# A change to a kernel

A Trainium2 kernel in Tile. Each change is traced through the code before it is run; then its result is given, and at the end why.

## The inputs

From the reference program:

~~~python
D_MODEL = 2048
BATCH = 1
SEQ = 256
DEPTH = 1
CTX_LEN = 256
GRID_W = 64
Q_BLOCK = 128
ROPE_THETA = 10000.0
EPS = 1e-6
ADA_CHUNKS = 6
A_HEADS = 16
A_KV_HEADS = 4
A_HEAD_DIM = 128
B_HEADS = 8
B_HEAD_DIM = 64
B_V_DIM = 2 * B_HEAD_DIM
A_Q = A_HEADS * A_HEAD_DIM
A_KV = A_KV_HEADS * A_HEAD_DIM
B_QK = B_HEADS * 2 * B_HEAD_DIM
B_V = B_HEADS * B_V_DIM
KV_WIDTH = 2 * A_KV + B_QK + B_V
IN_WIDTH = KV_WIDTH + A_Q + B_QK + 2 * D_MODEL
D_FF = -(-8 * D_MODEL // (3 * 256)) * 256
kernel_name = "hybrid_gqa_diffattn_prefix_dit_block"
_drawn_inputs = setup_inputs
def setup_inputs(seed: int = 0) -> dict:
    key = jax.random.key(seed)
    ks = jax.random.split(key, 24)
    f32 = jnp.float32
    L = DEPTH
    def w(k, shape, fan_in, s=1.0):
        return jax.random.normal(k, shape, f32) * (s * fan_in ** -0.5)
    def gain(k, shape):
        return 1.0 + 0.05 * jax.random.normal(k, shape, f32)
    return {
        'x': jax.random.normal(ks[0], (BATCH, SEQ, D_MODEL), f32),
        'c': jax.random.normal(ks[1], (BATCH, D_MODEL), f32),
        'ctx': jax.random.normal(ks[2], (BATCH, CTX_LEN, D_MODEL), f32),
        'c_ctx': jax.random.normal(ks[3], (D_MODEL,), f32),
        'w_ada': w(ks[4], (L, D_MODEL, ADA_CHUNKS * D_MODEL), D_MODEL, 0.5),
        'b_ada': 0.02 * jax.random.normal(ks[5], (L, ADA_CHUNKS * D_MODEL), f32),
        'norm1_g': gain(ks[6], (L, D_MODEL)),
        'w_in': w(ks[7], (L, D_MODEL, IN_WIDTH), D_MODEL),
        'q_norm_a': gain(ks[8], (L, A_HEAD_DIM)),
        'k_norm_a': gain(ks[9], (L, A_HEAD_DIM)),
        'q_norm_b': gain(ks[10], (L, B_HEAD_DIM)),
        'k_norm_b': gain(ks[11], (L, B_HEAD_DIM)),
        'lam_q1': 0.1 * jax.random.normal(ks[12], (L, B_HEAD_DIM), f32),
        'lam_k1': 0.1 * jax.random.normal(ks[13], (L, B_HEAD_DIM), f32),
        'lam_q2': 0.1 * jax.random.normal(ks[14], (L, B_HEAD_DIM), f32),
        'lam_k2': 0.1 * jax.random.normal(ks[15], (L, B_HEAD_DIM), f32),
        'subln_g': gain(ks[16], (L, B_V_DIM)),
        'w_br_a': w(ks[17], (L, A_Q, D_MODEL), A_Q),
        'w_br_b': w(ks[18], (L, B_V, D_MODEL), B_V),
        'w_out': w(ks[19], (L, D_MODEL, D_MODEL), D_MODEL),
        'norm2_g': gain(ks[20], (L, D_MODEL)),
        'w_ff_gate': w(ks[21], (L, D_MODEL, D_FF), D_MODEL),
        'w_ff_up': w(ks[22], (L, D_MODEL, D_FF), D_MODEL),
        'w_ff_down': w(ks[23], (L, D_FF, D_MODEL), D_FF),
    }
def setup_inputs(seed=0):
    import zlib
    import numpy as np
    out = dict(_drawn_inputs(seed))
    spreads = {}
    factors = {'norm1_g': 8.0,
     'q_norm_a': 8.0,
     'k_norm_a': 8.0,
     'q_norm_b': 8.0,
     'k_norm_b': 8.0,
     'lam_q1': 8.0,
     'lam_k1': 4.166,
     'lam_q2': 64.0,
     'lam_k2': 8.0,
     'subln_g': 7.505,
     'norm2_g': 3.681}
    for name, (base, spread) in spreads.items():
        noise = np.random.default_rng([zlib.crc32(name.encode()), seed]).standard_normal(out[name].shape)
        drawn = base * np.exp(spread * noise) if base else spread * noise
        out[name] = __import__('jax').numpy.asarray(drawn.astype(out[name].dtype))
    for name, factor in factors.items():
        out[name] = (out[name] * factor).astype(out[name].dtype)
    return out
~~~

## The kernel

This version passes the check below. Parts that the changes do not touch are left out, as marked.

~~~python
import math
from contextlib import ExitStack
import numpy as np
import concourse.bass as bass
import concourse.tile as tile
from concourse import mybir
from concourse._compat import with_exitstack
from concourse.masks import make_identity
F32 = mybir.dt.float32
F32R = mybir.dt.float32r
AF = mybir.ActivationFunctionType
ALU = mybir.AluOpType
AX = mybir.AxisListType
P = 128
D = 2048
NKT = D // P
SEQ = 256
CTX = 256
GRID_W = 64
ROPE_THETA = 10000.0
EPS = 1e-6
AH, AKV, AD = 16, 4, 128
BH, BD, BV = 8, 64, 128
KVW = 3072
# ... lines 25 to 28 left out
DFF = 5632
LAM_INIT = 0.8 - 0.6 * math.exp(-0.3 * 0)
CG = 512
WK = 2
WRAW = 7
BIG = 15
WHI = 3
WLO = 3
TURN = 3
TURN2 = 5
STEPS = ((0, 1), (1, 1), (2, 2), (4, 4), (8, 4), (12, 4))
@with_exitstack
def hybrid_block(ctx: ExitStack, tc: tile.TileContext, t: dict, out: bass.AP):
    nc = tc.nc
    big = ctx.enter_context(tc.tile_pool(name="big", bufs=BIG))
    wp = ctx.enter_context(tc.tile_pool(name="wp", bufs=3))
    tab = ctx.enter_context(tc.tile_pool(name="tab", bufs=1))
    scr = ctx.enter_context(tc.tile_pool(name="scr", bufs=2))
    sm = ctx.enter_context(tc.tile_pool(name="sm", bufs=4))
    dram = ctx.enter_context(tc.tile_pool(name="dram", bufs=1, space=bass.MemoryType.DRAM))
    psum = ctx.enter_context(tc.tile_pool(name="psum", bufs=2, space=bass.MemoryType.PSUM))
    def big_tile(name, dt=F32):
        return big.tile([P, 2048], dt, tag="big", name=name)
    def mm_ps(name="mm"):
        return psum.tile([P, CG], F32, tag="mm", bufs=4, name=name)
    def tp_ps(name="tp"):
        return psum.tile([P, CG], F32, tag="tp", bufs=2, name=name)
    def s_ps(name="s"):
        return psum.tile([P, CG], F32, tag="s", bufs=2, name=name)
    def scratch(name, n=CG, dt=F32, tag="scr", bufs=3):
        return scr.tile([P, n], dt, tag=tag, bufs=bufs, name=name)
    def small(name, n):
        return sm.tile([P, n], F32, tag=f"sm{n}", name=name)
    ident = tab.tile([P, P], F32, name="ident")
    make_identity(nc, ident)
    neghalf = tab.tile([P, 8], F32, name="neghalf")
    nc.gpsimd.memset(neghalf, -0.5)
    ones = tab.tile([P, 32], F32, name="ones")
# ... lines 67 to 69 left out
    head = scratch("head", P)[0:80, :]
# ... lines 71 to 73 left out
    sums = tab.tile([P, 24], F32, name="sums")
    ssq, r_tok = sums[:, 0:20].rearrange("p (i q) -> p i q", i=4), sums[:, 20:24]
    nc.gpsimd.memset(sums, EPS)
    tok_in = [big_tile(f"tok{q}").rearrange("p (i c) -> p i c", i=4) for q in range(4)]
    def load_tokens(src, i):
        for q in range(4):
            nc.sync.dma_start(out=tok_in[q][:, i, :], in_=src[0, i % 2 * P:(i % 2 + 1) * P, q * CG:(q + 1) * CG])
# ... lines 81 to 84 left out
    vt = tab.tile([P, 80], F32, name="vt")
# ... lines 86 to 89 left out
    last_pow = []
    def rstd_of(ss, n, dim, name, by=1.0):
        r = small(name, n)
        nc.vector.tensor_scalar(out=r, in0=ss, scalar1=by / dim, scalar2=EPS * by, op0=ALU.mult, op1=ALU.add)
        last_pow.append(nc.gpsimd.tensor_tensor(out=r, in0=r, in1=neghalf[:, 0:n], op=ALU.pow))
        return r
# ... lines 96 to 106 left out
        last_pow.append(nc.gpsimd.tensor_tensor(out=r, in0=r, in1=neghalf[:, 0:1], op=ALU.pow))
        return r
    def row_scale(i, r):
        xt = tok_in[0][:, i, 0:P]
        nc.vector.tensor_scalar(out=xt, in0=xt, scalar1=r, scalar2=None, op0=ALU.mult)
    r_of = []
    def spread_rstd():
        r_all = big_tile("r_all")[:, 0:4 * P].rearrange("p (i c) -> p i c", i=4)
        r_of.append(r_all)
        diag = scratch("diag")
        nc.vector.tensor_tensor(out=diag.rearrange("p (i c) -> p i c", i=4), in0=ident.unsqueeze(1).to_broadcast([P, 4, P]),
                                in1=r_tok.unsqueeze(2).to_broadcast([P, 4, P]), op=ALU.mult)
        ps = tp_ps("r_all")
        for g in range(4):
            nc.tensor.matmul(ps[32 * g:32 * g + 32, :], lhsT=ones, rhs=diag, start=True, stop=True)
        nc.scalar.copy(out=r_all, in_=ps.rearrange("p (i c) -> p i c", i=4))
    tok_t = {}
    def load_turned(q):
        tok_t[q] = big_tile(f"tok_t{q}").rearrange("p (i k c) -> p i k c", i=4, c=P)
        k0 = 1 if q == 0 else 0
        for i, nm in ((2, "x_t"), (0, "ctx_t")):
            nc.sync.dma_start(out=tok_t[q][:, i:i + 2, k0:], in_=t[nm][q].rearrange("p i (k c) -> p i k c", c=P)[:, :, k0:])
    def small_loads():
        kept = tab.tile([P, BV + AD + BD], F32, name="kept")
        nc.sync.dma_start(out=kept, in_=t["kept"].partition_broadcast(P).rearrange("p l d -> p (l d)"))
        used = scratch("used", 4 * BD + AD + BD, tag="p", bufs=4)
        nc.sync.dma_start(out=used, in_=t["used"].partition_broadcast(P).rearrange("p l d -> p (l d)"))
        turns_in = scratch("cs", 2 * AD + 2 * BD, tag="p", bufs=4)
        nc.sync.dma_start(out=turns_in, in_=t["rope"])
        lamv = used[:, 0:4 * BD].rearrange("p (i c) -> p i c", i=4)
        gains = {"ka": kept[:, BV:BV + AD], "kb": kept[:, BV + AD:], "qa": used[:, 4 * BD:4 * BD + AD], "qb": used[:, 4 * BD + AD:]}
        cosin = {"a": turns_in[:, 0:2 * AD].rearrange("p (i w c) -> p i w c", i=2, w=2),
                 "b": turns_in[:, 2 * AD:].rearrange("p (i w c) -> p i w c", i=2, w=2)}
        return lamv, kept[:, 0:BV], gains, cosin
    rope = {}
    neglam = sums[:, 8:9]
    def tables():
        for br, hd in (("a", AD), ("b", BD)):
            half = hd // 2
            for qk in ("q", "k"):
                g, tb = gains[qk + br], tab.tile([P, 2, 2, hd], F32, name=f"rp_{qk}{br}")
                for i in range(2):
                    for w in range(2):
                        for h in range(2):
                            nc.gpsimd.tensor_tensor(out=tb[:, i, w, h * half:(h + 1) * half], in0=cosin[br][:, i, w, :],
                                                    in1=g[:, h * half:(h + 1) * half], op=ALU.mult)
                rope[qk + br] = tb
    def lambdas():
        nc.vector.tensor_scalar(out=gsub, in0=gsub, scalar1=1.0 - LAM_INIT, scalar2=None, op0=ALU.mult)
        nc.vector.tensor_tensor(out=lamv[:, 0:2, :], in0=lamv[:, 0:2, :], in1=lamv[:, 2:4, :], op=ALU.mult)
        lam = small("lam", 2)
        nc.vector.tensor_reduce(out=lam, in_=lamv[:, 0:2, :], axis=AX.X, op=ALU.add)
        nc.scalar.activation(out=lam, in_=lam, func=AF.Exp)
        nc.vector.tensor_tensor(out=neglam, in0=lam[:, 1:2], in1=lam[:, 0:1], op=ALU.subtract)
        nc.vector.tensor_scalar(out=neglam, in0=neglam, scalar1=-LAM_INIT, scalar2=None, op0=ALU.add)
    last_hi, last_lo = [], []
    def load_raw(r0, c0, n=2):
        raw = wp.tile([P, WK, CG], F32, tag="wraw", bufs=WRAW, name="wraw")
        nc.sync.dma_start(out=raw[:, 0:n], in_=w_in[r0:r0 + P, c0:c0 + n * CG].rearrange("p (k c) -> p k c", c=CG))
        return raw
    def load_pair(r0, c0):
        return split_w(load_raw(r0, c0), WK)
    def load_w(src, r0, c0, nk=WK, in_big=False):
        raw = wp.tile([P, WK, CG], F32, tag="wraw", bufs=WRAW, name="wraw")
        nc.sync.dma_start(out=raw[:, 0:nk], in_=src[r0:r0 + nk * P, c0:c0 + CG].rearrange("(k p) c -> p k c", p=P))
        return split_w(raw, nk, in_big)
    def split_w(raw, nk, in_big=False, by=None):
        if in_big:
            both = big_tile("wbig", F32R).rearrange("p (h k c) -> p h k c", h=2, c=CG)
            hi, lo = both[:, 0], both[:, 1]
        else:
            hi = wp.tile([P, WK, CG], F32R, tag="whi", bufs=WHI, name="whi")
            lo = wp.tile([P, WK, CG], F32R, tag="wlo", bufs=WLO, name="wlo")
        last_hi.append(nc.scalar.copy(out=hi[:, 0:nk], in_=raw[:, 0:nk]))
        last_lo.append((by or nc.vector).tensor_tensor(out=lo[:, 0:nk], in0=raw[:, 0:nk], in1=hi[:, 0:nk].bitcast(F32), op=ALU.subtract))
        return hi, lo
    def mm3(ps, ah, al, wh, wl, first, last, skip=False):
        nc.tensor.matmul(ps, lhsT=ah, rhs=wh, start=first, stop=False, skip_group_check=skip)
        nc.tensor.matmul(ps, lhsT=ah, rhs=wl, start=False, stop=False, skip_group_check=skip)
        return nc.tensor.matmul(ps, lhsT=al, rhs=wh, start=False, stop=last, skip_group_check=skip)
    def split(hi, lo, src):
        nc.scalar.copy(out=hi, in_=src)
        nc.vector.tensor_tensor(out=lo, in0=src, in1=hi.bitcast(F32), op=ALU.subtract)
    class Parts:
        def __init__(self, name, nkt):
            self.name, self.nkt, self.tiles = name, nkt, {}
        def tile4(self, g):
            if g not in self.tiles:
                self.tiles[g] = big_tile(f"{self.name}{g}", F32R).rearrange("p (h k c) -> p h k c", h=2, c=SEQ)
            return self.tiles[g]
        def at(self, kt, c0=0, n=SEQ):
            v = self.tile4(kt // 4)
            return v[:, 0, kt % 4, c0:c0 + n], v[:, 1, kt % 4, c0:c0 + n]
        def four(self, g, c0=0, n=SEQ):
            v = self.tile4(g)
            return v[:, 0, :, c0:c0 + n], v[:, 1, :, c0:c0 + n]
    w_in = t["w_in"][0]
    w_ada = t["w_ada"][0]
    xT = Parts("xT", NKT)
    acc = {}
    for nm, n in (("ka", 1), ("va", 1), ("kb", 2), ("vb", 2)):
        acc[nm] = [big_tile(f"{nm}{i}") for i in range(n)]
    kv_of = [("ka", 0), ("va", 0), ("kb", 0), ("kb", 1), ("vb", 0), ("vb", 1)]
    def ada_cond(k0, nk):
        ncol = nk * P
        kk = 2 * CG // ncol
        n0 = k0 * P * 2 * D // (P * 2 * CG)
        mod = []
        for part in range(2):
            aps = s_ps("ada")
            held = []
            for q in range(0, NKT, kk):
                wt = wp.tile([P, 2 * CG], F32, tag="wraw", bufs=WRAW, name="wada").rearrange("p (k c) -> p k c", c=ncol)
                nc.sync.dma_start(out=wt, in_=t["ada_t"][n0].rearrange("p (k c) -> p k c", c=ncol))
                n0 += 1
                held += [(q + j, wt[:, j, :]) for j in range(kk)]
                last = q + kk == NKT
                if len(held) < 4 * kk and not last:
                    continue
                for k, rhs in held:
# ... lines 227 to 251 left out
    cT_of = {}
    def modulated(k0, nk):
        shift, scale = cond_of[k0]
        cT = big_tile("cT", F32R).rearrange("p (h k c) -> p h k c", h=2, c=CTX)
# ... lines 256 to 272 left out
    def keep_busy(n):
        idle = mm_ps("idle")
        with tc.issue_after(last_pe[0].ins):
            for _ in range(n):
                nc.tensor.transpose(out=idle[:, 0:P], in_=ident, identity=ident)
    def mod_first(tok):
        k0, nk = steps[0]
        shift, scale = cond_of[k0]
        w, c0 = (0, (tok - 2) * P) if tok >= 2 else (1, tok * P)
# ... lines 282 to 287 left out
        hi, lo = [v[:, x, 0, c0:c0 + P] for x in range(2)]
# ... lines 289 to 291 left out
        last_first.append(nc.vector.tensor_tensor(out=lo, in0=hx, in1=hi.bitcast(F32), op=ALU.subtract))
        firsts[tok] = hi, lo
    def kv_first(tok, cgs):
        hi, lo = firsts[tok]
        ps = {cg: mm_ps() for cg in cgs}
        for cg in cgs:
# ... lines 298 to 300 left out
        for cg in cgs:
            last_pe[0] = nc.tensor.matmul(ps[cg], lhsT=lo, rhs=ws0[cg][0], start=False, stop=True)
        for cg in cgs:
# ... lines 304 to 309 left out
    paired = {}
    def kv_group(k0, nk, cg, first=False):
        nm, idx = kv_of[cg]
        toks = (2, 3, 0, 1)
        ps = {}
        for tok in toks:
            ps[tok] = mm_ps()
        by = 1 if first else WK
        order = [(j, tok) for jj in range(0, nk, by) for tok in toks for j in range(jj, min(jj + by, nk))]
        wt = {}
        for n, (j, tok) in enumerate(order):
            if j // WK not in wt:
                if nk > 1:
                    wt[j // WK] = load_w(w_in, (k0 + j) * P, cg * CG, WK)
                else:
                    if cg % 2 == 0:
                        two = load_pair(k0 * P, cg * CG) if cg else load_w(w_in, k0 * P, 0, 1)
                        paired.update({cg + x: [h[:, x:x + 1] for h in two] for x in range(2)})
                    wt[0] = paired[cg]
            wh, wl = wt[j // WK]
            if tok >= 2:
                ah, al = xT.at(k0 + j, (tok - 2) * P, P)
            else:
                s0 = max(k for k in cT_of if k <= k0 + j)
                ah, al = [cT_of[s0][:, x, k0 + j - s0, tok * P:(tok + 1) * P] for x in range(2)]
            mm3(ps[tok], ah, al, wh[:, j % WK], wl[:, j % WK], j == 0, j == nk - 1)
            if j == nk - 1:
                dst = acc[nm][idx][:, tok * CG:(tok + 1) * CG]
                if first:
                    nc.scalar.copy(out=dst, in_=ps[tok])
                else:
                    nc.vector.tensor_tensor(out=dst, in0=ps[tok], in1=dst, op=ALU.add)
            if (n + 1) % (4 if first else 8) == 0 and n + 1 < len(order):
                yield None
        yield None
    def ada_pieces(a, chunk):
        for kt, hf in [(kt, hf) for kt in range(NKT) for hf in range(2)]:
            wt = wp.tile([P, 1024], F32, tag="wraw", bufs=WRAW, name="wada2")
            nc.sync.dma_start(out=wt, in_=w_ada[kt * P:(kt + 1) * P, chunk * D + hf * 1024: chunk * D + (hf + 1) * 1024])
            dst = a[:, hf * 1024:(hf + 1) * 1024]
            yield None
            with tc.issue_after(last_lo[-1].ins):
                if kt == 0:
                    nc.vector.tensor_scalar(out=dst, in0=wt, scalar1=sc[:, 0, 0:1], scalar2=None, op0=ALU.mult)
                else:
                    nc.vector.scalar_tensor_tensor(out=dst, in0=wt, scalar=sc[:, 0, kt:kt + 1], in1=dst, op0=ALU.mult, op1=ALU.add)
    row_d = dram.tile([4, 4, CG], F32, name="row_d")
    def rows_of(src, name):
        r = scratch(name)
        for g in range(4):
            nc.gpsimd.dma_start(out=r[32 * g:32 * g + 32, :],
                                in_=src[:, g * CG:(g + 1) * CG].partition_broadcast(32).rearrange("p l d -> p (l d)"))
        return r
    def ada_row(a, chunk, i, gain=None):
        sb = rows_of(t["b_ada"][:, chunk * D:(chunk + 1) * D], "adac_sb")
        ps = s_ps("adac")
        for g in range(4):
            nc.tensor.matmul(ps[32 * g:32 * g + 32, :], lhsT=ones, rhs=a[:, g * CG:(g + 1) * CG], start=True, stop=True)
        nc.vector.tensor_tensor(out=sb, in0=ps, in1=sb, op=ALU.add)
        if gain is not None:
            gr = rows_of(gain, "adac_g")
            nc.vector.scalar_tensor_tensor(out=sb, in0=sb, scalar=1.0, in1=gr, op0=ALU.add, op1=ALU.mult)
        nc.gpsimd.dma_start(out=row_d[i], in_=sb.rearrange("(g m) c -> g m c", m=32)[:, 0, :])
    def ada_everywhere(name, i):
        a = big_tile(name)
        nc.gpsimd.dma_start(out=a, in_=row_d[i].rearrange("(l g) c -> l (g c)", l=1).partition_broadcast(P).rearrange("p l d -> p (l d)"))
        return a
    def norm_rope(src, br, qk, tok):
        hd = AD if br == "a" else BD
        nh = CG // hd
        half = hd // 2
        sq = scratch("sq", tag="sq", bufs=2)
        nc.scalar.activation(out=sq, in_=src, func=AF.Square)
        ss = small("ss", nh)
        nc.vector.tensor_reduce(out=ss, in_=sq.rearrange("p (h d) -> p h d", d=hd), axis=AX.X, op=ALU.add)
        r = rstd_of(ss, nh, hd, "rstd", hd if qk == "q" else 1.0)
        s3 = src.rearrange("p (h d) -> p h d", d=hd)
        o = scratch("nr", tag="nr", bufs=2)
        o3 = o.rearrange("p (h d) -> p h d", d=hd)
        if tok is None:
            nc.vector.tensor_tensor(out=o3, in0=s3, in1=gains["k" + br].unsqueeze(1).to_broadcast([P, nh, hd]), op=ALU.mult)
        else:
            tb = rope[qk + br]
            nc.vector.tensor_tensor(out=o3, in0=s3, in1=tb[:, tok, 0, :].unsqueeze(1).to_broadcast([P, nh, hd]), op=ALU.mult)
            b3 = sq.rearrange("p (h d) -> p h d", d=hd)
            nc.vector.tensor_tensor(out=b3, in0=s3, in1=tb[:, tok, 1, :].unsqueeze(1).to_broadcast([P, nh, hd]), op=ALU.mult)
            nc.vector.tensor_tensor(out=o3[:, :, 0:half], in0=o3[:, :, 0:half], in1=b3[:, :, half:hd], op=ALU.subtract)
            nc.vector.tensor_tensor(out=o3[:, :, half:hd], in0=o3[:, :, half:hd], in1=b3[:, :, 0:half], op=ALU.add)
        nc.vector.tensor_tensor(out=o3, in0=o3, in1=r.unsqueeze(2).to_broadcast([P, nh, hd]), op=ALU.mult)
        return o
    kT = {}
    def keys(br, idx):
        kT[br, idx] = [big_tile(f"k{br}T{idx}", F32R).rearrange("p (h k) -> p h k", h=4) for _ in range(2)]
        held = None
        for tok in (0, 1, 2, 3, None):
            if tok is not None:
                o = norm_rope(acc["k" + br][idx][:, tok * CG:(tok + 1) * CG], br, "k", None if tok < 2 else tok - 2)
            if held:
# ... lines 408 to 411 left out
                dst = [k[:, :, h_tok * P:(h_tok + 1) * P] for k in kT[br, idx]]
                src = tp.rearrange("p (h q) -> p h q", h=4)
                split(*dst, src)
            held = None if tok is None else (o, tok)
            yield None
    v_a = []
    def values_a():
        va = acc["va"][0]
        hi, lo = big_tile("vah", F32R), big_tile("val", F32R)
        v_a.extend(v.rearrange("p (t c) -> p t c", c=CG) for v in (hi, lo))
        for tok in range(4):
            sl = slice(tok * CG, (tok + 1) * CG)
            split(hi[:, sl], lo[:, sl], va[:, sl])
            yield None
    a_done = []
    def keys_a():
        yield from keys("a", 0)
        yield from values_a()
        a_done.append(True)
    def take(gen, n):
        for _ in range(n):
            if next(gen, gen) is gen:
                return
    def drain(gen):
        for _ in gen:
            pass
    def ada_later():
        for i, (chunk, gain) in enumerate(((2, None), (4, t["norm2_g"]), (3, None))):
            a = big_tile(f"ada{chunk}")
            yield from ada_pieces(a, chunk)
            ada_row(a, chunk, i, gain)
    late = []
    def after(n, fn):
        late.append([n, fn])
    def tick():
        for e in list(late):
            e[0] -= 1
            if e[0] <= 0:
                late.remove(e)
                e[1]()
    def flush():
        while late:
            late.pop(0)[1]()
    BATCH = ((), (1, 4), (0, 1, 2, 3), (0, 1, 2, 3), (0, 1, 2, 3), ())
    steps = STEPS
    drain(ada_cond(*steps[0]))
    ws0 = {}
    def hold(cg, by=None):
        n = 2 if cg else 1
        wh, wl = split_w(raws[cg], n, by=by)
        for j in range(n):
            ws0[cg + j] = wh[:, j], wl[:, j]
    raws = {}
    for tok in (2, 3, 0, 1):
        load_tokens(t["x"] if tok >= 2 else t["ctx"], tok)
        if tok == 2:
            for cg in (2, 4):
                raws[cg] = load_raw(0, cg * CG)
            with tc.issue_after(last_asb[-1].ins):
                hold(2)
        elif tok == 3:
            raws[0] = load_raw(0, 0, 1)
    for tok, todo in ((2, ((2, (2, 3)), (2, (4, 5)))), (3, ((3, (2, 3)), (3, (4, 5)), (2, (0,)), (3, (0,)))),
# ... lines 475 to 482 left out
        if tok >= 2:
            with tc.issue_after(first_hi[-1].ins):
                hold(*((4, nc.gpsimd) if tok == 2 else (0,)))
        for of in todo:
            kv_first(*of)
    group_1 = kv_group(0, 2, 1, True)
    next(group_1)
    load_turned(0)
    spread_rstd()
    drain(ada_cond(*steps[1]))
    drain(modulated(*steps[1]))
    later = ada_later()
    later_keys = iter(())
    for si, (k0, nk) in enumerate(steps):
        if si == 0:
            continue
# ... lines 499 to 505 left out
        if si == 4:
            with tc.issue_after(last_lo[-1].ins):
                lambdas()
            tables()
        if last:
            later_keys = keys("b", 0)
        for n, cg in enumerate((1, 2, 3, 0, 4, 5) if si == 1 else (2, 3, 0, 4, 5, 1)):
            for half, _ in enumerate(group_1 if si == 1 and cg == 1 else kv_group(k0, nk, cg)):
                if half == 0 and n in BATCH[si]:
                    take(nxt, 1)
                if si == 3 and n >= 4:
                    take(later, 2)
                elif si > 3:
                    take(later, 1)
                if last and n > 0:
                    take(later_keys, 1)
            if n >= 4:
                drain(nxt)
                take(mod, 2)
        drain(mod)
    def project(src, hl, nkt, c0, evac, kt0=0, side=None, head=1, tail=1, hook=None, halves=False):
        ps = [mm_ps() for _ in range(2)]
        nt = nkt // WK
        order = [(i, tk) for i in range(nt) for tk in range(2)]
        order[:2 * head] = [(i, tk) for tk in range(2) for i in range(head)]
        order[-2 * tail:] = [(i, tk) for tk in range(2) for i in range(nt - tail, nt)]
        wt = {}
        for n, (i, tk) in enumerate(order):
            if i not in wt:
                wt[i] = load_w(src, i * WK * P, c0, in_big=WHI <= i < head or nt - tail <= i < nt - WHI)
            wh, wl = wt[i]
            cols = (slice(0, CG),)
            if halves and n + 1 == len(order):
                cols = (slice(0, CG // 2), slice(CG // 2, CG))
            for c in cols:
                for j in range(WK):
                    k = i * WK + j
                    ah, al = hl.at(kt0 + k, tk * P, P)
                    mm3(ps[tk][:, c], ah, al, wh[:, j, c], wl[:, j, c], k == 0, k == nkt - 1, c.start > 0)
                if len(cols) > 1:
                    evac(tk, ps[tk], c)
            if len(cols) == 1 and i == nt - 1 and (tail > 1 or tk == 1):
                for x in ([tk] if tail > 1 else range(2)):
                    evac(x, ps[x])
            if hook:
                hook(i, tk)
            if n % 2:
                tick()
                if side:
                    side()
                yield None
    oT = Parts("oT", AH + BH)
    o_tiles = {}
    def o_raw(h, n=1):
        if h // 8 not in o_tiles:
            o_tiles[h // 8] = big_tile(f"o{h // 8}")
        return o_tiles[h // 8][:, h % 8 * SEQ:(h % 8 + n) * SEQ]
    def o_parts(g):
        hi, lo = oT.four(g)
        split(hi, lo, o_raw(g * 4, 4).rearrange("p (k c) -> p k c", k=4))
    def softmax(sp):
        mx = small("mx", 1)
        nc.vector.tensor_reduce(out=mx, in_=sp, axis=AX.X, op=ALU.max, negate=True)
        p = scratch("p", tag="p", bufs=4)
        rs = small("rs", 1)
        nc.scalar.activation(out=p, in_=sp, func=AF.Exp, bias=mx, accum_out=rs)
        nc.vector.reciprocal(out=rs, in_=rs)
        return p, rs
    def q_evac(qT, br):
        def f(tk, ps):
            o = norm_rope(ps, br, "q", tk)
            def turn():
                tp = tp_ps("qtp")
                for h in range(4):
                    nc.tensor.transpose(out=tp[:, h * P:(h + 1) * P], in_=o[:, h * P:(h + 1) * P], identity=ident)
                src = tp.rearrange("p (h q) -> p h q", h=4)
                split(qT[:, 0, :, tk * P:(tk + 1) * P], qT[:, 1, :, tk * P:(tk + 1) * P], src)
            after(5 + tk, turn)
        return f
    q_of = {}
    def q_group(br, grp):
        qT = big_tile("qT", F32R).rearrange("p (h k c) -> p h k c", h=2, c=SEQ)
        q_of[br, grp] = qT
        return project(w_in, xT, NKT, (QA0 if br == "a" else QB0) + grp * CG, q_evac(qT, br), side=side_work)
# ... lines 590 to 603 left out
        tk = u % 2
# ... lines 605 to 647 left out
        tk = u % 2
# ... lines 649 to 660 left out
        nc.scalar.copy(out=o_raw(AH + grp * 4 + hh)[:, tk * P:(tk + 1) * P], in_=tp[:, 0:P])
    def unit(br, u):
        return (u // 4, u % 4) if br == "a" else (u // 8, u // 2 % 4)
    gate_d = dram.tile([2, 2, P, D], F32, name="gate_d")
    prod_d = dram.tile([2, P, D], F32, name="prod_d")
    def to_dram(dst, cg):
        def f(tk, ps):
            g = scratch("gate")
            nc.scalar.copy(out=g, in_=ps)
            nc.gpsimd.dma_start(out=dst[tk, :, cg * CG:(cg + 1) * CG], in_=g)
        return f
# ... lines 672 to 674 left out
    def side_work():
        if next(chores[-1], chores[-1]) is chores[-1] and not quiet:
            turns[0] += 1
            take(later, 1 if turns[0] % (3 if a_done else 2) else 0)
# ... lines 679 to 706 left out
    def on():
        for w in list(work):
            if next(w, w) is w:
                work.remove(w)
# ... lines 711 to 738 left out
    for _ in fill:
        on()
    w_bra, w_out = t["w_br_a"][0], t["w_out"][0]
    mT = Parts("mT", NKT)
    for cg in range(4):
        m, gs = [], []
        def load_gated():
            for tk in range(2):
                m.append(scratch(f"m{tk}"))
                nc.gpsimd.dma_start(out=m[tk], in_=prod_d[tk, :, cg * CG:(cg + 1) * CG])
                yield None
                for w in (1, 0):
                    g = scratch("gin", tag="p", bufs=4)
                    nc.gpsimd.dma_start(out=g, in_=gate_d[w, tk, :, cg * CG:(cg + 1) * CG])
                    yield None
                    with tc.issue_after(last_hi[-1].ins):
                        nc.scalar.activation(out=g, in_=g, func=AF.Sigmoid)
                    if w == 1:
                        with tc.issue_after(last_lo[-1].ins):
                            nc.vector.tensor_tensor(out=m[tk], in0=m[tk], in1=g, op=ALU.mult)
                gs.append(g)
        def gated(tk, ps):
            g = gs[tk]
            nc.vector.tensor_tensor(out=g, in0=ps, in1=g, op=ALU.mult)
            nc.vector.tensor_tensor(out=m[tk], in0=m[tk], in1=g, op=ALU.add)
            after(2 + tk, turn(tk))
        def turn(tk, cg=cg, m=m):
            def f():
                tp = tp_ps("mtp")
                for j in range(4):
                    nc.tensor.transpose(out=tp[:, j * P:(j + 1) * P], in_=m[tk][:, j * P:(j + 1) * P], identity=ident)
                hi, lo = mT.four(cg, tk * P, P)
                split(hi, lo, tp.rearrange("p (h q) -> p h q", h=4))
            return f
        gates = load_gated()
        for k, _ in enumerate(project(w_bra, oT, AH, cg * CG, gated)):
            if k > 3:
                take(later, 1)
            if cg == 0 and k < 4:
                on()
                if k == 3:
                    assert not work
                    o_parts(3)
            take(gates, 1)
    drain(later)
    a2, s_all, b_all = [ada_everywhere(nm, i) for i, nm in enumerate(("a2", "s_all", "b_all"))]
    xn = [big_tile(f"xn{i}") for i in range(2)]
    ssx = [sums[:, 0:4], sums[:, 4:8]]
    x2_d = dram.tile([2, P, D], F32, name="x2_d")
    def out_evac(cg):
        def f(tk, ps):
            xr = scratch("xr", tag="p", bufs=4)
            nc.gpsimd.dma_start(out=xr, in_=t["x"][0, tk * P:(tk + 1) * P, cg * CG:(cg + 1) * CG])
            y = xn[tk][:, cg * CG:(cg + 1) * CG]
            nc.vector.tensor_tensor(out=y, in0=ps, in1=a2[:, cg * CG:(cg + 1) * CG], op=ALU.mult)
            nc.vector.tensor_tensor(out=y, in0=y, in1=xr, op=ALU.add)
            junk = scratch("junk_x")
            nc.scalar.activation(out=junk, in_=y, func=AF.Square, accum_out=ssx[tk][:, cg:cg + 1])
            nc.gpsimd.dma_start(out=x2_d[tk, :, cg * CG:(cg + 1) * CG], in_=y)
            if cg == 3:
                scaled(tk, 3)
        return f
    hT = Parts("hT", NKT)
    rows = {}
    def scaled(tk, q):
        y = xn[tk][:, q * CG:(q + 1) * CG]
        rows[tk, q] = scratch("z") if q == 3 else y
        nc.vector.tensor_tensor(out=rows[tk, q], in0=y, in1=s_all[:, q * CG:(q + 1) * CG], op=ALU.mult)
    def norm2(tk):
        ss = small("ssx_s", 1)
        nc.vector.tensor_reduce(out=ss, in_=ssx[tk], axis=AX.X, op=ALU.add)
        r = rstd_of(ss, 1, D, "rstd2")
        for q in range(4):
            h = rows[tk, q]
            nc.vector.scalar_tensor_tensor(out=h, in0=h, scalar=r, in1=b_all[:, q * CG:(q + 1) * CG], op0=ALU.mult, op1=ALU.add)
        yield None
        for q in range(4):
            tp = tp_ps("htp") if q % 2 == 0 else s_ps("htp")
            for j in range(4):
                nc.tensor.transpose(out=tp[:, j * P:(j + 1) * P], in_=rows[tk, q][:, j * P:(j + 1) * P], identity=ident)
            hi, lo = hT.four(q, tk * P, P)
            split(hi, lo, tp.rearrange("p (h q) -> p h q", h=4))
            yield None
    norm2_of = [norm2(tk) for tk in range(2)]
    def tail_hook(i, tk):
        j = i - (NKT // WK - TURN2)
        if j == TURN2 - 1:
            take(norm2_of[tk], 1)
        if tk == 1 and j >= TURN2 - 2:
            take(norm2_of[0], 2)
    def head_hook(i, tk):
        if tk == 0 and TURN2 - 2 <= i < TURN2:
            take(norm2_of[1], 2)
    for cg in range(4):
        gen = project(w_out, mT, NKT, cg * CG, out_evac(cg), **(dict(tail=TURN2, hook=tail_hook) if cg == 3 else {}))
        if cg == 3:
            next(gen)
            for q in range(3):
                for tk in range(2):
                    scaled(tk, q)
        drain(gen)
    w_g, w_u, w_d = t["w_ff_gate"][0], t["w_ff_up"][0], t["w_ff_down"][0]
    NFT = DFF // P
    fT = Parts("fT", NFT)
    turn_d = dram.tile([2 * (DFF // CG), P, CG], F32, name="turn_d")
    def turned(src, dst_hi, dst_lo, cg, tk):
        part = scratch("fpart", tag="nr", bufs=2)
        nc.vector.transpose(out=part, in_=src)
        whole = scratch("fturn", tag="sq", bufs=2)
        held = turn_d[2 * cg + tk]
        nc.gpsimd.dma_start(out=held, in_=part)
        blocks = held.rearrange("(a i) (k b j) -> b i k a j", a=4, k=4, b=4)
        for b in range(4):
            nc.gpsimd.dma_start(out=whole[32 * b:32 * b + 32].rearrange("p (k a j) -> p k a j", k=4, a=4), in_=blocks[b])
        after(10 + 2 * tk, lambda: split(dst_hi, dst_lo, whole.rearrange("p (k q) -> p k q", k=4)))
    for cg in range(DFF // CG):
        if cg == 2:
            a5 = big_tile("ada5")
            a5_gen = ada_pieces(a5, 5)
        act = [scratch(f"act{tk}") for tk in range(2)]
        def g_evac(tk, ps):
            nc.scalar.activation(out=act[tk], in_=ps, func=AF.Silu)
        def u_evac(tk, ps):
            nc.vector.tensor_tensor(out=act[tk], in0=ps, in1=act[tk], op=ALU.mult)
            turned(act[tk], *fT.four(cg, tk * P, P), cg, tk)
        drain(project(w_g, hT, NKT, cg * CG, g_evac, **(dict(head=TURN2, hook=head_hook) if cg == 0 else {})))
        if cg > 1:
            take(a5_gen, 2)
        drain(project(w_u, hT, NKT, cg * CG, u_evac))
        if cg > 1:
            take(a5_gen, 2)
    drain(a5_gen)
    ada_row(a5, 5, 3)
    a5 = ada_everywhere("a5", 3)
    for cg in range(4):
        xr = {}
        def d_evac(tk, ps, c=slice(0, CG)):
            if tk not in xr:
                xr[tk] = scratch("xr2", tag="p", bufs=4)
                nc.gpsimd.dma_start(out=xr[tk], in_=x2_d[tk, :, cg * CG:(cg + 1) * CG])
            y = scratch("y")[:, c]
            c0, c1 = cg * CG + c.start, cg * CG + c.stop
            nc.vector.tensor_tensor(out=y, in0=ps[:, c], in1=a5[:, c0:c1], op=ALU.mult)
            nc.vector.tensor_tensor(out=y, in0=y, in1=xr[tk][:, c], op=ALU.add)
            (nc.sync if cg == 3 else nc.gpsimd).dma_start(out=out[0, tk * P:(tk + 1) * P, c0:c1], in_=y)
        drain(project(w_d, fT, NFT, cg * CG, d_evac, tail=TURN if cg == 3 else 1, halves=cg == 3))
_INS = ["x", "c", "ctx", "c_ctx", "w_ada", "b_ada", "norm1_g", "w_in", "q_norm_a", "k_norm_a", "q_norm_b", "k_norm_b",
        "lam_q1", "lam_k1", "lam_q2", "lam_k2", "subln_g", "w_br_a", "w_br_b", "w_out", "norm2_g",
        "w_ff_gate", "w_ff_up", "w_ff_down"]
def _rope_table(head_dim):
    n = head_dim // 4
    f = (np.float32(ROPE_THETA) ** (-np.arange(n, dtype=np.float32) / np.float32(n))).astype(np.float32)
    rows = SEQ // GRID_W
    row = np.repeat(np.arange(rows, dtype=np.float32), GRID_W)
    col = np.tile(np.arange(GRID_W, dtype=np.float32), rows)
    ang = np.concatenate([row[:, None] * f, col[:, None] * f], axis=-1).astype(np.float32)
    return np.stack([np.cos(ang), np.sin(ang)], axis=1).astype(np.float32)
def kernel(**inputs):
    import concourse.bacc as bacc
    from concourse.bass_utils import run_bass_kernel_spmd
    nc = bacc.Bacc("TRN2", target_bir_lowering=False, num_devices=1)
    arrays, t = {}, {}
    given = {n: np.ascontiguousarray(inputs[n]) for n in _INS}
    for nm in ("x", "ctx"):
        turned = given[nm].reshape(2, P, NKT // 4, 4, P).transpose(2, 4, 0, 3, 1)
        given[nm + "_t"] = np.ascontiguousarray(turned).reshape(4, P, 2, CG)
    rope = [_rope_table(hd).reshape(2, P, hd).transpose(1, 0, 2).reshape(P, 2 * hd) for hd in (AD, BD)]
    given["rope"] = np.ascontiguousarray(np.concatenate(rope, axis=1))
    given["head"] = np.concatenate([given[nm].reshape(-1, P) for nm in ("c", "c_ctx")]
                                   + [given["b_ada"][0, 0:2 * D].reshape(-1, P), given["norm1_g"][0].reshape(-1, P)])
    given["kept"] = np.concatenate([given[nm][0] for nm in ("subln_g", "k_norm_a", "k_norm_b")])[None]
    given["used"] = np.concatenate([given[nm][0] for nm in ("lam_q1", "lam_q2", "lam_k1", "lam_k2", "q_norm_a", "q_norm_b")])[None]
    cond = given["w_ada"][0, :, 0:2 * D].reshape(NKT, P, 2, D)
    pieces = []
    for k0, nk in STEPS:
        kk = 8 // nk
        part = cond[:, :, :, k0 * P:(k0 + nk) * P].reshape(NKT // kk, kk, P, 2, nk * P)
        pieces.append(part.transpose(3, 0, 2, 1, 4).reshape(2 * NKT // kk, P, 2 * CG))
    given["ada_t"] = np.ascontiguousarray(np.concatenate(pieces))
    for name, a in given.items():
        arrays[f"in_{name}_dram"] = a
        t[name] = nc.dram_tensor(f"in_{name}_dram", a.shape, mybir.dt.from_np(a.dtype), kind="ExternalInput").ap()
    out = nc.dram_tensor("out_0_dram", (1, SEQ, D), F32, kind="ExternalOutput").ap()
    with tile.TileContext(nc) as tc:
        hybrid_block(tc, t, out)
    r = run_bass_kernel_spmd(nc, [arrays], core_ids=[0])
    return r.results[0]["out_0_dram"]
~~~

## The check

Each version is built for the chip and then run in the instruction-level simulator with its race detector on. The run must end, and the outputs must be finite and agree with the reference within bounds. A version can fail by a data race, a semaphore race, a deadlock, NaN or inf, wrong values, a read of memory that it has not written, or a refusal by the build. The simulator fills memory that was never written with NaN and refuses most reads of bytes that still belong to an earlier tile. Tile gives a tile its slot at its first write; tiles of one tag take their slots in the order in which the code first writes them, while other ready work may be reordered; a deadlock over slots is found when the kernel is built. The race detector takes semaphore waits and drains, with what follows from them, as order. Queue order serves between TensorE's matmuls and transposes, except in the row-tile case below; on another engine it does not order a compute instruction's write after an earlier compute instruction's read, whatever the distance. It also counts as data races, when nothing orders them, two engines on one PSUM bank and 32-partition quadrant, reads included; two matmuls from different row tiles of one tiling mode into one bank and quadrant; and two Pool instructions in which different Q7 cores both read or both write the same 16 partitions, the cores being counted from each operand's start partition. A wait on an engine's compute instruction covers its earlier compute instructions. Most reads of SBUF or PSUM bytes last written under another tensor's name are refused, padding included.

## Change 1, to the kernel above

~~~diff
--- before.py
+++ after.py
@@ -1,5 +1,5 @@
 import math
-from contextlib import ExitStack
+from contextlib import ExitStack, nullcontext
 import numpy as np
 import concourse.bass as bass
 import concourse.tile as tile
@@ -170,15 +170,17 @@
         raw = wp.tile([P, WK, CG], F32, tag="wraw", bufs=WRAW, name="wraw")
         nc.sync.dma_start(out=raw[:, 0:nk], in_=src[r0:r0 + nk * P, c0:c0 + CG].rearrange("(k p) c -> p k c", p=P))
         return split_w(raw, nk, in_big)
-    def split_w(raw, nk, in_big=False, by=None):
+    def split_w(raw, nk, in_big=False, by=None, late=False):
         if in_big:
             both = big_tile("wbig", F32R).rearrange("p (h k c) -> p h k c", h=2, c=CG)
             hi, lo = both[:, 0], both[:, 1]
         else:
             hi = wp.tile([P, WK, CG], F32R, tag="whi", bufs=WHI, name="whi")
             lo = wp.tile([P, WK, CG], F32R, tag="wlo", bufs=WLO, name="wlo")
-        last_hi.append(nc.scalar.copy(out=hi[:, 0:nk], in_=raw[:, 0:nk]))
-        last_lo.append((by or nc.vector).tensor_tensor(out=lo[:, 0:nk], in0=raw[:, 0:nk], in1=hi[:, 0:nk].bitcast(F32), op=ALU.subtract))
+        with tc.issue_after(last_hi[-1].ins) if late else nullcontext():
+            last_hi.append(nc.scalar.copy(out=hi[:, 0:nk], in_=raw[:, 0:nk]))
+        with tc.issue_after(last_lo[-1].ins) if late else nullcontext():
+            last_lo.append((by or nc.vector).tensor_tensor(out=lo[:, 0:nk], in0=raw[:, 0:nk], in1=hi[:, 0:nk].bitcast(F32), op=ALU.subtract))
         return hi, lo
     def mm3(ps, ah, al, wh, wl, first, last, skip=False):
         nc.tensor.matmul(ps, lhsT=ah, rhs=wh, start=first, stop=False, skip_group_check=skip)
@@ -354,20 +356,16 @@
                 else:
                     nc.vector.scalar_tensor_tensor(out=dst, in0=wt, scalar=sc[:, 0, kt:kt + 1], in1=dst, op0=ALU.mult, op1=ALU.add)
     row_d = dram.tile([4, 4, CG], F32, name="row_d")
-    def rows_of(src, name):
+    def rows_of(n, name):
         r = scratch(name)
-        for g in range(4):
-            nc.gpsimd.dma_start(out=r[32 * g:32 * g + 32, :],
-                                in_=src[:, g * CG:(g + 1) * CG].partition_broadcast(32).rearrange("p l d -> p (l d)"))
+        nc.gpsimd.dma_start(out=r, in_=t["rows"][n])
         return r
-    def ada_row(a, chunk, i, gain=None):
-        sb = rows_of(t["b_ada"][:, chunk * D:(chunk + 1) * D], "adac_sb")
+    def ada_row(a, i, sb, gr=None):
         ps = s_ps("adac")
         for g in range(4):
             nc.tensor.matmul(ps[32 * g:32 * g + 32, :], lhsT=ones, rhs=a[:, g * CG:(g + 1) * CG], start=True, stop=True)
         nc.vector.tensor_tensor(out=sb, in0=ps, in1=sb, op=ALU.add)
-        if gain is not None:
-            gr = rows_of(gain, "adac_g")
+        if gr is not None:
             nc.vector.scalar_tensor_tensor(out=sb, in0=sb, scalar=1.0, in1=gr, op0=ALU.add, op1=ALU.mult)
         nc.gpsimd.dma_start(out=row_d[i], in_=sb.rearrange("(g m) c -> g m c", m=32)[:, 0, :])
     def ada_everywhere(name, i):
@@ -436,10 +434,16 @@
         for _ in gen:
             pass
     def ada_later():
-        for i, (chunk, gain) in enumerate(((2, None), (4, t["norm2_g"]), (3, None))):
+        for i, chunk in enumerate((2, 4, 3)):
             a = big_tile(f"ada{chunk}")
-            yield from ada_pieces(a, chunk)
-            ada_row(a, chunk, i, gain)
+            rows = []
+            for n, _ in enumerate(ada_pieces(a, chunk)):
+                if n == 2 * NKT - 3:
+                    rows.append(rows_of(i, "adac_sb"))
+                if n == 2 * NKT - 2 and chunk == 4:
+                    rows.append(rows_of(4, "adac_g"))
+                yield None
+            ada_row(a, i, *rows)
     late = []
     def after(n, fn):
         late.append([n, fn])
@@ -523,16 +527,17 @@
                 drain(nxt)
                 take(mod, 2)
         drain(mod)
-    def project(src, hl, nkt, c0, evac, kt0=0, side=None, head=1, tail=1, hook=None, halves=False):
+    def project(src, hl, nkt, c0, evac, kt0=0, side=None, head=1, tail=1, hook=None, in_big=(), wt=None, halves=False):
         ps = [mm_ps() for _ in range(2)]
         nt = nkt // WK
         order = [(i, tk) for i in range(nt) for tk in range(2)]
         order[:2 * head] = [(i, tk) for tk in range(2) for i in range(head)]
-        order[-2 * tail:] = [(i, tk) for tk in range(2) for i in range(nt - tail, nt)]
-        wt = {}
+        if tail > 1:
+            order[-2 * tail:] = [(i, tk) for tk in range(2) for i in range(nt - tail, nt)]
+        wt = {} if wt is None else wt
         for n, (i, tk) in enumerate(order):
             if i not in wt:
-                wt[i] = load_w(src, i * WK * P, c0, in_big=WHI <= i < head or nt - tail <= i < nt - WHI)
+                wt[i] = load_w(src, i * WK * P, c0, in_big=i in in_big)
             wh, wl = wt[i]
             cols = (slice(0, CG),)
             if halves and n + 1 == len(order):
@@ -781,16 +786,23 @@
                     o_parts(3)
             take(gates, 1)
     drain(later)
-    a2, s_all, b_all = [ada_everywhere(nm, i) for i, nm in enumerate(("a2", "s_all", "b_all"))]
+    b_all = ada_everywhere("b_all", 2)
     xn = [big_tile(f"xn{i}") for i in range(2)]
     ssx = [sums[:, 0:4], sums[:, 4:8]]
     x2_d = dram.tile([2, P, D], F32, name="x2_d")
+    def row_piece(name, i, cg):
+        r = scratch(name, tag="p", bufs=4)
+        nc.gpsimd.dma_start(out=r, in_=row_d[i, cg:cg + 1, :].partition_broadcast(P).rearrange("p l d -> p (l d)"))
+        return r
+    s_of = {}
     def out_evac(cg):
+        a2 = row_piece("a2", 0, cg)
+        s_of[cg] = row_piece("s2", 1, cg)
         def f(tk, ps):
             xr = scratch("xr", tag="p", bufs=4)
             nc.gpsimd.dma_start(out=xr, in_=t["x"][0, tk * P:(tk + 1) * P, cg * CG:(cg + 1) * CG])
             y = xn[tk][:, cg * CG:(cg + 1) * CG]
-            nc.vector.tensor_tensor(out=y, in0=ps, in1=a2[:, cg * CG:(cg + 1) * CG], op=ALU.mult)
+            nc.vector.tensor_tensor(out=y, in0=ps, in1=a2, op=ALU.mult)
             nc.vector.tensor_tensor(out=y, in0=y, in1=xr, op=ALU.add)
             junk = scratch("junk_x")
             nc.scalar.activation(out=junk, in_=y, func=AF.Square, accum_out=ssx[tk][:, cg:cg + 1])
@@ -803,7 +815,7 @@
     def scaled(tk, q):
         y = xn[tk][:, q * CG:(q + 1) * CG]
         rows[tk, q] = scratch("z") if q == 3 else y
-        nc.vector.tensor_tensor(out=rows[tk, q], in0=y, in1=s_all[:, q * CG:(q + 1) * CG], op=ALU.mult)
+        nc.vector.tensor_tensor(out=rows[tk, q], in0=y, in1=s_of[q], op=ALU.mult)
     def norm2(tk):
         ss = small("ssx_s", 1)
         nc.vector.tensor_reduce(out=ss, in_=ssx[tk], axis=AX.X, op=ALU.add)
@@ -820,24 +832,28 @@
             split(hi, lo, tp.rearrange("p (h q) -> p h q", h=4))
             yield None
     norm2_of = [norm2(tk) for tk in range(2)]
+    w_g, w_u, w_d = t["w_ff_gate"][0], t["w_ff_up"][0], t["w_ff_down"][0]
+    first_w = {}
     def tail_hook(i, tk):
-        j = i - (NKT // WK - TURN2)
-        if j == TURN2 - 1:
+        if i == NKT // WK - 1:
+            if tk == 0:
+                for x in range(3):
+                    raw = wp.tile([P, WK, CG], F32, tag="wraw", bufs=WRAW, name="wraw")
+                    nc.sync.dma_start(out=raw, in_=w_g[x * WK * P:(x + 1) * WK * P, 0:CG].rearrange("(k p) c -> p k c", p=P))
+                    first_w[x] = split_w(raw, WK, True, late=True)
             take(norm2_of[tk], 1)
-        if tk == 1 and j >= TURN2 - 2:
+        if tk == 1 and i >= NKT // WK - 2:
             take(norm2_of[0], 2)
     def head_hook(i, tk):
-        if tk == 0 and TURN2 - 2 <= i < TURN2:
+        if tk == 0 and i >= NKT // WK - 2:
             take(norm2_of[1], 2)
     for cg in range(4):
-        gen = project(w_out, mT, NKT, cg * CG, out_evac(cg), **(dict(tail=TURN2, hook=tail_hook) if cg == 3 else {}))
-        if cg == 3:
-            next(gen)
-            for q in range(3):
-                for tk in range(2):
-                    scaled(tk, q)
+        gen = project(w_out, mT, NKT, cg * CG, out_evac(cg), **(dict(tail=TURN2, hook=tail_hook, in_big=(6, 7)) if cg == 3 else {}))
+        next(gen)
+        if cg:
+            for tk in range(2):
+                scaled(tk, cg - 1)
         drain(gen)
-    w_g, w_u, w_d = t["w_ff_gate"][0], t["w_ff_up"][0], t["w_ff_down"][0]
     NFT = DFF // P
     fT = Parts("fT", NFT)
     turn_d = dram.tile([2 * (DFF // CG), P, CG], F32, name="turn_d")
@@ -861,6 +877,8 @@
         def u_evac(tk, ps):
             nc.vector.tensor_tensor(out=act[tk], in0=ps, in1=act[tk], op=ALU.mult)
             turned(act[tk], *fT.four(cg, tk * P, P), cg, tk)
+        if cg == DFF // CG - 1:
+            sb5 = rows_of(3, "adac_sb")
         drain(project(w_g, hT, NKT, cg * CG, g_evac, **(dict(head=TURN2, hook=head_hook) if cg == 0 else {})))
         if cg > 1:
             take(a5_gen, 2)
@@ -868,7 +886,7 @@
         if cg > 1:
             take(a5_gen, 2)
     drain(a5_gen)
-    ada_row(a5, 5, 3)
+    ada_row(a5, 3, sb5)
     a5 = ada_everywhere("a5", 3)
     for cg in range(4):
         xr = {}
@@ -908,6 +926,8 @@
                                    + [given["b_ada"][0, 0:2 * D].reshape(-1, P), given["norm1_g"][0].reshape(-1, P)])
     given["kept"] = np.concatenate([given[nm][0] for nm in ("subln_g", "k_norm_a", "k_norm_b")])[None]
     given["used"] = np.concatenate([given[nm][0] for nm in ("lam_q1", "lam_q2", "lam_k1", "lam_k2", "q_norm_a", "q_norm_b")])[None]
+    rows = [given["b_ada"][0, n * D:(n + 1) * D] for n in (2, 4, 3, 5)] + [given["norm2_g"][0]]
+    given["rows"] = np.stack([np.repeat(r.reshape(4, CG), 32, axis=0) for r in rows])
     cond = given["w_ada"][0, :, 0:2 * D].reshape(NKT, P, 2, D)
     pieces = []
     for k0, nk in STEPS:
~~~

### Trace

1. The hunks, in order.
   - The import gains `nullcontext`.
   - `split_w` gains `late`, which adds NoSync edges behind the last hi and lo instructions.
   - `rows_of` becomes one DMA from `t["rows"][n]`, and `ada_row` takes ready tiles `sb`, `gr` (tag `scr`, 3 slots).
   - `ada_later` loads those rows at pieces 29 and 30.
   - `project` gains `in_big` and `wt`, guards the tail reorder, and drops the computed big rule.
   - `a2` and `s_all` become `row_piece` tiles (tag `p`, 4 slots); `scaled` reads `s_of[q]`.
   - `tail_hook` splits three `w_g` blocks into `first_w` (tag `big`), and `head_hook` moves to `i >= NKT // WK - 2`.
   - The `w_out` loop passes `in_big=(6, 7)` and calls `scaled` one group later.
   - `sb5` is loaded at the last FF group.
   - The host adds `rows`, five blocks of [128, 512].

2. Host rows. Each 2048 row is reshaped to (4, 512) and repeated 32 times on axis 0, so partitions 32g..32g+31 hold columns g*512 onwards. That is the layout the four broadcast DMAs wrote. Order (2, 4, 3, 5) then the gain matches `rows_of(i)` for chunks 2, 4, 3, `rows_of(3)` for chunk 5 and `rows_of(4)` for norm2_g. The generic input loop declares `t["rows"]`. This closes on the `np.repeat` line.

3. `ada_later` counts. `ada_pieces` yields 16*2 = 32 times, n = 0..31. `adac_sb` is loaded at n = 29, the gain at n = 30 for chunk 4 only, and `ada_row(a, i, *rows)` runs after exhaustion. The last update is emitted when the generator resumes after n = 31, before `ada_row`, so `a` is complete.
   Could sb and gr with m0 and m1 exhaust three `scr` slots in a cycle? A late `gr` waits for an m tile. That tile is freed by `gated` and `turn`, which do not read `adac`. No cycle appears among the printed uses.

4. `project` order with tail = 1. For nt = 8 the unguarded slice would set the last two entries to (7,0), (7,1), which they already are. The new `if tail > 1` changes nothing there.

5. `w_out`, cg = 3, tail = 5. The order is (0,0),(0,1),(1,0),(1,1),(2,0),(2,1), then (3..7,0), then (3..7,1). Weights 3, 4, 5 take the three `whi`/`wlo` slots, freed by 0, 1, 2. Weights 6 and 7 go to `big`. All five can be live until the tk = 1 pass. Closed by `in_big=(6, 7)`.

6. Tag `p` in the `w_out` loop. `out_evac(cg)` is evaluated before the generator starts, so `a2` and `s2` are first written ahead of `xr`. At cg = 1 the live set is s2_0, a2_1, s2_1, and `scaled(tk, 0)` after `next(gen)` frees s2_0. Then xr tiles cycle through what is free. For cg = 3, `scaled(tk, 3)` reads `s_of[3]` inside the evacuation, loaded earlier. At `next(gen)` of group cg the previous group's `y` is already emitted, since it was drained. The rows 0, 1, 2 of `row_d` are all written before by `drain(later)`. Closes.

7. Norm of token half 0. At (7,0) the evacuation comes first (`i == nt - 1 and (tail > 1 ...)`), which runs `scaled(0, 3)`. The hook then takes `norm2_of[0]` once: scale and bias. At (6,1) it takes two, at (7,1) two more, so the four `hT` groups of tk = 0 are written. At (7,1) `norm2_of[1]` gets its single first step, after `scaled(1, 3)`. At the end of `w_out`, tk = 1 has no transposed part at all in `hT`: columns 128..255 of each group, hi and lo, are unwritten.

8. `first_w`. Three raw tiles come from `w_g[x*256:(x+1)*256, 0:512]`, split into `big`. The hi copy and lo subtraction are legal SBUF operations. Who reads them? The name occurs in the definition and in `tail_hook`; the only call that could consume it is the FF one, a context line that reads `drain(project(w_g, hT, NKT, cg * CG, g_evac, **(dict(head=TURN2, hook=head_hook) if cg == 0 else {})))`. It passes neither `wt` nor `in_big`. So the tiles are written and never read, which wastes slots but is not in itself a fault.

9. That call by hand, cg = 0, head = 5, nt = 8. The order is (0,0),(1,0),(2,0),(3,0),(4,0),(0,1),(1,1),(2,1),(3,1),(4,1),(5,0),(5,1),(6,0),(6,1),(7,0),(7,1). The old hook fired at (3,0) and (4,0), before (0,1). The new condition `tk == 0 and i >= NKT // WK - 2` fires only at (6,0) and (7,0), each after that entry's matmuls.

10. Suspicion: does (0,1) read an `hT` half not yet produced? It calls `hl.at(0, 128, 128)`, then `mm3` with `ah` = group 0, hi, slot 0, columns 128..255. The writer is `hi, lo = hT.four(q, tk * P, P)` then `split`, inside `norm2(1)`, past its first yield. Its first such step is emitted at (6,0), the thirteenth entry; (0,1) is the sixth. Entries (0,1) to (5,1), k = 0..11, read groups 0, 1 and 2 before any write is emitted. A dependency tracker sees a read followed by a write and orders the write after the read, so no schedule can deliver the proper bytes. The two takes at (6,0) write groups 0 and 1, and at (7,0) groups 2 and 3; even (6,1) reads group 3 (k = 12, 13) before its write.

11. What are those bytes? `hT` tiles come from `big`, whose 15 slots have carried tokens, keys, values, Q and output parts. The tk = 1 half still has an earlier tile's bytes, a refused read. If a slot half had never been written it would be NaN.

12. Could the build stop first, on slots? In the same call `in_big` is empty, so weights 0..4 all want `whi`, with three slots. Weight 3 waits for weight 0, which is released after (0,1). The matmul (3,0) precedes (0,1) in the code. Is that a cycle? (0,1) goes to `ps[1]`, another bank, needs only weight 0 and the `hT` half, and has no dependency on (3,0); with no writer emitted it waits on nothing from `norm2(1)`. Ready work may be reordered, so the scheduler can issue (0,1), (1,1), (2,1) ahead and free the slots. If the builder instead kept the matmuls in code order, it would be a deadlock at build. The dependencies alone do not force that.

13. Remaining place: `sb5` takes one `scr` slot from FF group 10, beside two `act` tiles, three in all. `act` tiles free after `turned`, and `ada_row(a5, 3, sb5)` uses `sb5` before `y` tiles need the slots. Closes.

14. Weighing. The read of the unwritten tk = 1 half of `hT` happens on every schedule, since its writers are emitted later. The slot shortage of step 12 is possible as an earlier stop but is avoidable by reordering. The forecast is a refused read of bytes that still hold another tile's data, in the first FF gate projection; deadlock ranks second.

Verdict before the run: it reads memory that it has not written, or goes out of bounds (chance of passing: 2 in 100).

### Result

The version read memory that it had not written, or went out of bounds.

~~~text
RuntimeError: Attempt to read data for sbuf tensor hT0_8658 (id: 1489) accessed memory that's potentially conflicting with
  - oT1_6680 (line 51, id: 1142)
~~~

## Trying a fix

Step 10 found it: in the first `w_g` projection, entry (0,1) reads columns 128..255 of hT0_8658 (id 1489) before `norm2(1)` writes them. The bytes belong to oT1_6680 (line 51, id 1142), the earlier tile in that `big` slot. Steps 8 and 9 hold.

~~~diff
--- before.py
+++ after.py
@@ -880,5 +880,5 @@
         if cg == DFF // CG - 1:
             sb5 = rows_of(3, "adac_sb")
-        drain(project(w_g, hT, NKT, cg * CG, g_evac, **(dict(head=TURN2, hook=head_hook) if cg == 0 else {})))
+        drain(project(w_g, hT, NKT, cg * CG, g_evac, **(dict(head=NKT // WK, hook=head_hook, in_big=(6, 7), wt=first_w) if cg == 0 else {})))
         if cg > 1:
             take(a5_gen, 2)
~~~

All eight tk = 0 entries now come first, so the hooks at (6,0) and (7,0) write four `hT` groups before (0,1). Eight live weights take three `first_w` tiles, three `whi`/`wlo` pairs and two `big` tiles. With `hT`, `xn` and `b_all` that is 12 of 15 `big` slots. While `w_out` ends, the count reaches 15 before `hT3`, which takes the slot of `mT0`, free after (1,1). A later hidden fault remains the main risk. Chance of passing: 84 in 100.

The patched version passed the check.

The run bears out that these arguments cure the fault: the writers of the tk = 1 halves now come before (0,1), and the three `first_w` tiles are read. The patched version was not run on a chip. It gives up the alternation of the two halves over weights 5, 6 and 7, so all eight split weights stay live until the tk = 1 pass. No run tested `head`, `in_big` or `wt` alone, so none of them is proven singly.

## Why change 1 failed

The rule that decides comes from the check: most reads of bytes that still belong to an earlier tile are refused, these matmul reads among them. The code emits the writers after the reads, so Tile has no write for those reads to wait on.

Before the change the same call was safe, because `TURN2 - 2 <= i < TURN2` fired at (3,0) and (4,0), just before (0,1).

A chip, not run, would multiply stale bytes: wrong values.

The trace in hindsight. Step 10 decided it, building on steps 7 and 9. Step 11's doubt between an earlier tile's bytes and unwritten memory is settled by `oT1`, an output part as it listed. Step 12's doubt is settled as well: the failure is a refused read, so the build got past the slot shortage. The patched version lacks that shortage, since `first_w` and `in_big` leave only weights 3, 4 and 5 for the three slots; it also reads the tiles that step 8 found unread. Step 3 reached only the printed uses.

To carry over. When a hook that emits a tile's writers is moved to a later loop index, list the consumer's visiting order with the arguments actually passed at its call site, and check that each half of the tile is written before its first read. A new parameter or prefetched dictionary that no call passes is a sign that the call was left behind.
